# A change to a kernel

A Trainium2 kernel in raw Bass. Each change is traced through the code before it is run; then its result is given, and at the end why.

## The inputs

From the reference program:

~~~python
D_MODEL = 1024
BATCH = 1
SEQ = 512
DEPTH = 2
GRID_W = 64
CTX_LEN = 256
N_MIXERS = 2
N_FNET_LAYERS = (DEPTH + 1) // 2
N_RWKV_LAYERS = DEPTH // 2
N_VRES_LAYERS = N_RWKV_LAYERS - 1
FNET_GROUPS = 4
FNET_GROUP_DIM = D_MODEL // FNET_GROUPS
HEAD_SIZE = 64
N_HEADS = D_MODEL // HEAD_SIZE
D_DECAY_LORA = 64
D_AAA_LORA = 64
D_MV_LORA = 32
D_GATE_LORA = 128
N_DIRS = 2
N_EXPERTS = 16
D_EXPERT = 1024
CAPACITY_FACTOR = 2
NORM_EPS = 1e-6
LNX_EPS = 64e-5
HEAD_DIM = 64
N_GROUP_HEADS = 4
GROUP_WIDTH = N_GROUP_HEADS * HEAD_DIM
MIX_WIDTH = 4 * GROUP_WIDTH
MLA_Q_RANK = 256
MLA_KV_RANK = 128
MLA_NOPE = 64
MLA_ROPE = 32
MLA_V = 64
SWA_KV_HEADS = 2
SWA_WINDOW = 128
IDX_HEADS = 8
IDX_DIM = 32
DSA_TOPK = 256
FOX_HEADS = 4
D_FF = 4 * D_MODEL
ROPE_THETA = 10000.0
Q_BLOCK = 128
EPS = 1e-6
IN_WIDTH = sum(IN_SPLITS)
_drawn_inputs = setup_inputs
def setup_inputs(seed=0):
    out = dict(first_inputs(seed))
    for name, value in second_inputs(seed + 1).items():
        if name != "x":
            out[name + "_2"] = value
    return out
def setup_inputs(seed=0):
    import zlib
    import numpy as np
    out = dict(_drawn_inputs(seed))
    spreads = {}
    factors = {'ada_b': 3.033,
     'fnet_bo': 7.535,
     'rw_w1': 3.38,
     'rw_w2': 3.361,
     'rw_lnx_b': 8.0,
     'mla_q_norm_2': 8.0,
     'mla_kv_norm_2': 5.794,
     'swa_sinks_2': 8.0,
     'fox_b_f_2': 3.88}
    for name, (base, spread) in spreads.items():
        noise = np.random.default_rng([zlib.crc32(name.encode()), seed]).standard_normal(out[name].shape)
        drawn = base * np.exp(spread * noise) if base else spread * noise
        out[name] = __import__('jax').numpy.asarray(drawn.astype(out[name].dtype))
    for name, factor in factors.items():
        out[name] = (out[name] * factor).astype(out[name].dtype)
    return out
~~~

## The kernel

This version passes the check below. Parts that the changes do not touch are left out, as marked.

~~~python
import concourse.bass as bass
from concourse import mybir
from contextlib import ExitStack, contextmanager
import itertools
import math
import numpy as np
D = 1024
KT = D // 128
NX, NC = 512, 256
NE = 16
CAPX, CAPC = 2 * NX // NE, 2 * NC // NE
FILL = CAPX + CAPC
HALF = 512
RING = 3
ADA_SLABS, FNET_SLABS, EXPERT_SLABS, RWKV_SLABS, LAYER_SLABS = 12, 3, 6, 9, 24
# ... lines 16 to 20 left out
HEADS = 4
# ... lines 22 to 26 left out
_n = 0
# ... lines 28 to 33 left out
_n = 0
# ... lines 35 to 42 left out
_n = 0
# ... lines 44 to 48 left out
FN = {}
_n = 0
for _name, _w in [("C", 2 * 129), ("S", 2 * 128), ("cx", 2 * 257), ("cc", 129), ("sx", 2 * 255), ("sc", 127), ("alt", 386), ("w128", 1024)]:
    FN[_name] = (_n, _n + _w)
# ... lines 53 to 60 left out
RK_PE, RK_DVE, RK_ACT, RK_POOL = [], [], [], []
LV_DVE, LV_ACT, LV_POOL = [], [], []
# ... lines 63 to 94 left out
    _k, _rest = _name[0], _name[1:]
# ... lines 96 to 106 left out
    elif _k in ("bc", "y"):
# ... lines 108 to 113 left out
        _d, _l, _g = _rest
# ... lines 115 to 135 left out
AT_PE, AT_DVE, AT_ACT = [], [], []
# ... lines 137 to 166 left out
    _k = _name[0]
# ... lines 168 to 178 left out
class Steps:
    def __init__(self, order):
        self.order, self.last = order, 0
    def next(self, *name):
        at = place_in(self.order, name)
        n, self.last = at - self.last, at
        assert n > 0, name
        return n
    def one(self, *name):
        n = self.next(*name)
        assert n == 1, name
        return n
    def rest(self):
        n, self.last = len(self.order) - self.last, 0
        return n
# ... lines 194 to 197 left out
    def at(self, more=0):
        v = self.n + more
        for i, per in self.loops:
            v = i * per + v
        return v
# ... lines 203 to 207 left out
EX_DVE = {
    True: ["hid0", "putc", "hid1", "ys0", "ys1",
           "sx0", "sx1", "sx2", "sx3", "sc0", "sx4", "sx5", "sx6", "sx7", "sc1"],
# ... lines 211 to 218 stand in the diff
    True: {
# ... lines 220 to 238 left out
def place_in(order, name):
    return order.index(name) + 1
# ... lines 241 to 244 left out
        self.bank, self.width = 0, 8
        self.doubled = False
        self.first = False
    def add(self, name):
        self.t[name].n += 1
        return 1
    def next(self, name):
        self.t[name].n += 1
        return self.t[name].at()
    def first_bank(self):
        self.bank = 0
        return self.t["filled"].at()
# ... lines 257 to 260 left out
    def next_bank(self):
        self.bank += 1
        return self.K.banks[(self.bank - 1) % self.width]
# ... lines 264 to 266 left out
    def slot(self):
        name = self.source()
        return self.t[name].n % RING + (RING if name == "more" else 0)
    def landed(self):
        turn = self.t[self.source()]
        v = 16 * (turn.n // RING + 1)
        for i, per in turn.loops:
            v = i * (16 * per // RING) + v
        return v
    def next_slab(self):
        at = self.slot()
        self.t[self.source()].n += 1
        return (self.K.first_ring if self.first else self.K.ring)[at]
    @contextmanager
    def loop(self, name, turns):
        first = {k: t.n for k, t in self.t.items()}
        with self.eng.Fori(0, turns) as i:
            for k, t in self.t.items():
                t.loops.append((i, PER.get(name, {}).get(k, 0)))
            yield i
            for k, t in self.t.items():
                t.loops.pop()
                got = t.n - first[k]
                if got and got != PER.get(name, {}).get(k, 0):
                    self.K.wrong.add((name, k, got))
                if got:
                    t.n = first[k] + PER.get(name, {}).get(k, 0) * turns
def build(nc, slabs_d, vecs_d, tabs1_d, tabs2_d, aux_d, lora_d, x_d, ctx_d, out_d, kv_d):
# ... lines 295 to 299 left out
    with stack:
        def sb(name, shape):
            return stack.enter_context(nc.sbuf_tensor(name, shape, f32))
        def sem(name):
            return stack.enter_context(nc.semaphore(name))
        ring = [sb(f"ring{s}", [128, KT, HALF]) for s in range(RING)]
        resx, resc = sb("resx", [128, KT, NX]), sb("resc", [128, KT, NC])
        hx, hc = sb("hx", [128, KT, NX]), sb("hc", [128, KT, NC])
        vecs, tabs1 = sb("vecs_sb", [128, NVEC]), sb("tabs1_sb", [128, NTAB1])
        mod = sb("mod", [128, 2, 6, KT, 2])
        mods = mod[:, :, :, :, :].rearrange("p l j k c -> p (l j k) c")
        cell = sb("cell", [1, 1])[:, :]
        tiny = sb("tiny", [128, 1])[:, :]
        work = sb("work", [128, WORK])
        PB = stack.enter_context(nc.psum_tensor("bank", [128, 8, 512], f32))
        P = [PB[:, i, :] for i in range(8)]
        slab_loaded = [sem(f"slab_loaded{s}") for s in range(2 * RING)]
# ... lines 317 to 320 left out
        norm_dve, norm_act, norm_pe, norm_pool = (sem(n) for n in ("norm_dve", "norm_act", "norm_pe", "norm_pool"))
        final_squared, gain_squared, final_added, final_summed = (sem(n) for n in ("final_squared", "gain_squared", "final_added", "final_summed"))
        squares_added, early_added = sem("squares_added"), sem("early_added")
        late_summed, late_copied, late_turned, late_placed, late_ready = (sem(n) for n in ("late_summed", "late_copied", "late_turned", "late_placed", "late_ready"))
        mix_filled, mix_drained = sem("mix_filled"), sem("mix_drained")
        ff_pe, ff_act, ff_drained, ff_made, ff_pool, ff_turned = (sem(n) for n in ("ff_pe", "ff_act", "ff_drained", "ff_made", "ff_pool", "ff_turned"))
# ... lines 327 to 332 stand in the diff
        asked, answered, tables_loaded, aux_loaded, stored = (sem(n) for n in ("asked", "answered", "tables_loaded", "aux_loaded", "stored"))
# ... lines 334 to 336 left out
        def vec(name):
            return vecs[:, VEC[name][0]:VEC[name][1]]
# ... lines 339 to 348 left out
        def flat(t):
            return t[:, :, :].rearrange("p a b -> p (a b)")
        ident, ones, headones = tab("ident"), tab("ones"), tab("headones")
# ... lines 352 to 354 left out
        norm_g = vec("norm_g").rearrange("p (l j k) -> p l j k", l=2, j=2)
        mixes = vec("mix").rearrange("p (j k) -> p j k", j=6)
        rwp = vec("rwp").rearrange("p (q j) -> p q j", q=KT + 1)
        router = vec("router").rearrange("p (l k e) -> p l k e", l=2, k=KT)
        layer2 = vec("layer2").rearrange("p (l j) -> p l j", l=2)
        segx = (resx, hx, NX, 0)
        segc = (resc, hc, NC, 1)
        sqx, sqc = cut(work, 0, KT, NX), cut(work, KT * NX, KT, NC)
        rstd = cut(work, KT * (NX + NC), NX + NC)
# ... lines 364 to 370 stand in the diff
        AO, o = cut(work, o, 3, 4 * 128), o + 12 * 128
# ... lines 372 to 375 left out
        w128, o = cut(work, o, D), o + D
        assert o <= 16384
        ux, uc = cut(work, 16384, KT, NX), cut(work, 16384 + KT * NX, KT, NC)
        wsum = [cut(work, 16384 + 4096 * q, 8, HALF) for q in range(2)]
        o = 16384 + 8192
        nyq, o = cut(work, o, KT, 2), o + 2 * KT
        ghalf, o = cut(work, o, KT, 2), o + 2 * KT
        ngate, o = cut(work, o, KT, 2), o + 2 * KT
# ... lines 384 to 393 left out
        slot, o = cut(work, o, 768), o + 768
# ... lines 395 to 406 left out
        index = stack.enter_context(nc.sbuf_tensor("index", [128, 2], mybir.dt.uint32))
# ... lines 408 to 413 left out
        best, best_place = slot[0:48, 0:CAPX], slot[0:48, CAPX:2 * CAPX]
        places_x, gates_x, places_c, gates_c = (slot[:, 2 * CAPX + NE // 2 * q:2 * CAPX + NE // 2 * (q + 1)] for q in range(4))
        before = KT * (NX + NC) + NX + NC
        wide_router, before = cut(work, before, 2, KT, 32), before + 2 * KT * 32
        logit_shift, before = cut(work, before, 6, NE), before + 6 * NE
        less_shift, before = work[0:NE, before:before + 2], before + 2
        token_root, before = cut(work, before, 6), before + 6
# ... lines 421 to 432 left out
        used = o
# ... lines 434 to 523 left out
        S, o = cut(work, o, HEADS, NX), o + HEADS * NX
# ... lines 525 to 561 left out
        spread, o = cut(tabs1, o, 256), o + 256
# ... lines 563 to 572 left out
        lows, sums, esink = ([cut(hcf, o + at + HEADS * j, HEADS) for j in range(2)] for at in (0, 8, 16))
# ... lines 574 to 598 left out
        def ex_count(order, l, i, name, first=0):
# ... lines 600 to 608 left out
        def ex_bank(l, name):
            return P[EX_BANK[l == 0][name][0]]
# ... lines 611 to 616 stand in the diff
        def wide(what, half):
            if what == "r":
# ... lines 619 to 622 left out
        def rk_done(engine, p, *name):
            order = {"pe": RK_PE, "dve": RK_DVE, "act": RK_ACT, "pool": RK_POOL}[engine]
            return {"pe": rk_pe, "dve": rk_dve, "act": rk_act, "pool": rk_pool}[engine], rk_count(order, p, name)
        def lv_done(engine, p, *name):
            order = {"lvd": LV_DVE, "lva": LV_ACT, "lvp": LV_POOL}[engine]
# ... lines 628 to 648 left out
        lv_dve, lv_act, lv_pool = (sem(n) for n in ("lv_dve", "lv_act", "lv_pool"))
        block = stack.enter_context(nc.Block())
        @block.sync
# ... lines 652 to 659 stand in the diff
                at = n % (2 * RING)
                sp.dma_start(K.ring[at].rearrange("p a b -> p (a b)") if at >= RING else flat(ring[at]), slabs_d[first]).then_inc(slab_loaded[at], 16)
            def load_first(n, first):
                at = (n - ADA_SLABS - FNET_SLABS) % (2 * RING)
                sp.dma_start(K.first_ring[at].rearrange("p a b -> p (a b)") if at > RING else flat(K.first_ring[at]), slabs_d[first]).then_inc(slab_loaded[at], 16)
            def single(first, last, apart):
                for n in range(first, last):
                    sp.wait_ge(slab_used, n + 1 - apart)
                    load(n + RING)
            def experts(l, first, apart):
                others = {1: ("act", "g0"), 3: ("dve", "hid0"), 5: ("act", "g1"), 7: ("dve", "hid1"), 10: ("dve", "ys0"), 11: ("dve", "ys1")}
                def pair(i, last=False):
                    by_pe = 0
                    for q in range(12):
                        if q in others:
                            engine, step = others[q]
# ... lines 676 to 688 left out
            for n in range(RING):
                load(n)
            e0 = ADA_SLABS + FNET_SLABS + LATE_SLABS
            m0 = e0 + NE * EXPERT_SLABS
# ... lines 693 to 703 stand in the diff
            sp.wait_ge(*rt_done("dve", "rows"))
            sp.dma_start(token_places, tabs1_d[:, TAB1["places"][0]:TAB1["places"][1]]).then_inc(places_loaded, 16)
            for n in range(f0, e0):
                sp.wait_ge(slab_used, n + 1)
# ... lines 708 to 750 left out
        def _(pe):
            me = Side(pe, K)
            t = me.t
            def mm(out, lhsT, rhs, k, n):
                return pe.matmul(out, lhsT, rhs, start=(k == 0), stop=(k == n - 1))
            def square_sum(k, parts):
                pe.wait_ge(norm_act, me.next("na"))
                for sq, b, n in parts:
                    m = mm(b[:, 0:n], ones, sq[:, k, 0:n], k, KT)
                if k == KT - 1:
                    m.then_inc(norm_pe, me.add("np"))
# ... lines 762 to 772 left out
            def kept_warm(b, n, width=512):
                for _ in range(n):
                    pe.matmul(b[:, 0:width], ident, tabs1[:, 0:width], start=True, stop=True)
# ... lines 776 to 786 left out
            def dense(segs, first=None, again=None):
# ... lines 788 to 799 left out
                pe.drain().then_inc(slab_used, 1)
            def dense_summed(segs, parts, n):
                for half in range(2):
                    dense(segs, again=(norm_dve, me.t["nd"].at(1)))
# ... lines 804 to 820 stand in the diff
                bank, q = (P[4], n) if n < 4 else (P[5], n - 4) if n < 6 else (P[2], n - 6) if n < 10 else (P[4], n - 10)
                for k in range(KT):
                    for g in range(4):
                        m = mm(bank[32 * g:32 * g + 32, 128 * q:128 * q + 128], cs[:, k, :], w[:, k, 128 * g:128 * g + 128], k, KT)
                if n in (3, 5, 9, 11):
                    m.then_inc(late_summed, 1)
                pe.drain().then_inc(slab_used, 1)
            def late_rows_turned(part):
                b, first, count = late_parts[part]
# ... lines 830 to 859 stand in the diff
                        pe.wait_ge(drained, me.reused())
                    b = me.next_bank()
                    name, wide_ = ("S", 128) if part is AO else ("C", 129)
                    for q in range(2):
                        for k in range(2):
# ... lines 865 to 867 left out
                            if i == 4:
# ... lines 869 to 875 stand in the diff
                mm(b[0:n, 0:257], of(AN)[0:2, :], fn("alt")[0:2, 0:257], 0, 3)
# ... lines 877 to 880 left out
            for g in range(4):
                for part in range(2):
# ... lines 883 to 887 left out
                    else:
                        mm(b[:, 0:255], AO[:, 0, 128 * g:128 * g + 128], fn("sx", 0, 255), 0, 2)
                        mm(b[:, 0:255], AO[0:127, 1, 128 * g:128 * g + 128], fn("sx", 1, 255)[0:127, :], 1, 2)
# ... lines 891 to 901 stand in the diff
            def raw_logits(tiles):
                pe.wait_ge(norm_dve, me.t["nd"].at(max(tiles) + 1))
                for h, b, n, j in ((resx, P[4], NX, 0), (resc, P[5], NC, 1)):
                    for k in tiles:
# ... lines 906 to 912 stand in the diff
                    for j in range(2):
                        m = mm(P[5][:, 16 + NE * j:16 + NE * j + NE], less_shift[:, j:j + 1].to_broadcast([NE, 128]), ident[0:NE, 0:NE], 0, 1)
                    m.then_inc(rt_pe, rt.one("spread"))
                if f == 6:
# ... lines 917 to 923 stand in the diff
                    b = me.next_bank()
                    n = 386 if part == 0 else 382
# ... lines 926 to 932 stand in the diff
            added_squares(1, [(sqx, P[6], NX), (sqc, P[7], NC)])
            raw_logits(range(4, KT)).then_inc(rt_pe, rt.one("raw"))
# ... lines 935 to 937 left out
            def first_routing():
# ... lines 939 to 976 left out
                def spread(b, at, rows, count, table, places):
# ... lines 978 to 982 left out
                spread(P[7], 0, of_x, CAPX, best_place, x_places)
                spread(P[7], 32, of_c, CAPC, best_place, c_places).then_inc(rt_pe, rt.one("index"))
                spread(P[6], 8, of_x, CAPX, best, x_places)
# ... lines 986 to 992 stand in the diff
                else:
# ... lines 994 to 1726 left out
        def _(act):
            me = Side(act, K)
            t = me.t
            def tile_square(k, segs, wait=True):
                if wait:
                    act.wait_ge(norm_dve, me.next("nd"))
                for res, sq in segs:
                    m = act.activation(sq[:, k, :], res[:, k, :], ACT.Square)
                m.then_inc(norm_act, me.add("na"))
            def tile_squares(segs, wait=True):
                for k in range(KT):
                    tile_square(k, segs, wait)
            def root(root, parts):
                act.wait_ge(norm_pe, me.next("np"))
                at = 0
                for b, n in parts:
                    act.activation(root[:, at:at + n], b[:, 0:n], ACT.Ln, bias=tiny, scale=1.0 / D)
                    at += n
                act.drain()
                act.activation(root[:, 0:at], root[:, 0:at], ACT.Exp, scale=-0.5).then_inc(norm_act, me.add("na"))
            def shifts(segs, l, which):
                for k in range(KT):
                    act.wait_ge(norm_dve, me.next("nd"))
                    for h, j in segs:
# ... lines 1751 to 1773 stand in the diff
                act.wait_ge(late_summed, summed)
                act.activation(late[first // LATE_SLABS][:, first % LATE_SLABS:first % LATE_SLABS + n, :].rearrange("p a b -> p (a b)"), bank[:, 0:128 * n], ACT.Copy).then_inc(late_copied, 1)
            def first_routing():
                rt = Steps(RT_ACT)
# ... lines 1778 to 2172 left out
        def _(v):
            me = Side(v, K)
            t = me.t
            def pass_on():
                v.memset(cell, 0.0)
            def tt(out, a, b, op):
                v.tensor_tensor(out, a, b, op)
            def ts(out, a, s1, op0, s2=None, op1=None):
                if op1 is None:
                    v.tensor_scalar(out, a, s1, None, op0)
                else:
                    v.tensor_scalar(out, a, s1, s2, op0, op1)
            def stt(out, a, s, b, op0, op1):
                v.scalar_tensor_tensor(out, a, s, b, op0, op1)
            def bc(x, *shape):
                return x.to_broadcast(list(shape))
# ... lines 2189 to 2191 left out
            def scaled(segs, root, gain):
                for k in range(KT):
# ... lines 2194 to 2197 left out
                    m.then_inc(norm_dve, me.add("nd"))
            def modulated(l, which):
                return lambda k, j: mod[:, l, 3 * which + 1, k, j:j + 1]
# ... lines 2201 to 2235 stand in the diff
            tt(nyq, nyq, mod[:, 0, 0, :, :], ALU.add)
# ... lines 2237 to 2249 stand in the diff
                    b = me.next_bank()
                    w = 256 if part is AO else 258
# ... lines 2252 to 2257 stand in the diff
                    v.wait_ge(filled, me.next("filled"))
                    b = me.next_bank()
                    v.tensor_copy(dst[:, g, :], b[:, 0:n]).then_inc(drained, 1)
            v.wait_ge(filled, me.next("filled"))
            v.tensor_copy(FM[0:4, :], me.next_bank()[0:4, 0:386]).then_inc(drained, 1)
# ... lines 2263 to 2268 stand in the diff
            for f in range(KT):
                if f == 4:
                    v.wait_ge(*rt_done("pe", "spread"))
# ... lines 2272 to 2274 left out
                for part in range(2):
                    v.wait_ge(filled, me.next("filled"))
                    b = me.next_bank()
                    for res, n, j, at in ((resx, NX, 0, 0), (resc, NC, 1, (257, 255)[part])):
                        half = n // 2
                        first, last = res[:, f, part:half + 1 - part], res[:, f, n - 1:half:-1]
                        near = b[:, at:at + half + 1 - 2 * part]
                        far = near[:, 1:half] if part == 0 else near
# ... lines 2283 to 2293 left out
                v.tensor_tensor(expert_strips[:, NX:768], P[5][:, 0:NC], rstd[:, NX:768], ALU.mult).then_inc(rt_dve, rt.one("rows"))
# ... lines 2295 to 2300 left out
                v.tensor_tensor(aff, aff, bc(amax.unsqueeze(2), 128, 6, NE), ALU.subtract).then_inc(rt_dve, rt.one("less"))
# ... lines 2302 to 2306 left out
                v.tensor_tensor(aff, aff, bc(amax.unsqueeze(2), 128, 6, NE), ALU.mult).then_inc(rt_dve, rt.one("soft"))
# ... lines 2308 to 2320 left out
                v.tensor_copy(best_place[32:48, 0:CAPC], best_index[32:48, 0:CAPC]).then_inc(rt_dve, rt.one("best"))
                v.wait_ge(*rt_done("pe", "index"))
                v.tensor_copy(index_x[:, :], P[7][:, 0:8])
                v.tensor_scalar(index_c[:, :], P[7][0:2 * CAPC, 32:40], float(NX), None, ALU.add).then_inc(rt_dve, rt.one("index"))
# ... lines 2325 to 2329 left out
                v.tensor_copy(index_kept[:, :], P[6][0:CAPX, 16:16 + NE]).then_inc(rt_dve, rt.one("tables"))
# ... lines 2331 to 2613 left out
                v.tensor_tensor(Bc[d][:, cs_, :], p3, bc(ETd[d][:, cs_].unsqueeze(2), 128, GC, CH), ALU.mult).then_inc(rk_dve, rk.one("bc", d, b))
# ... lines 2615 to 2731 left out
                v.scalar_tensor_tensor(resx[:, f, :], b[:, :], mod[:, 1, 2, f, 0:1], resx[:, f, :], ALU.mult, ALU.add).then_inc(norm_dve, me.add("nd"))
# ... lines 2733 to 2752 left out
            with me.loop("layer", 2) as l:
# ... lines 2754 to 2821 left out
                v.drain().then_inc(asked, me.add("asked"))
                ts(sink, pv[:, 19:23], -1.0, ALU.mult)
                v.drain()
# ... lines 2825 to 2831 stand in the diff
                tt(lf, VT[:, :, TM_W - 4:TM_W], bc(pv[:, 23:27].unsqueeze(1), 128, 4, 4), ALU.add)
# ... lines 2833 to 2901 left out
                    v.tensor_tensor(resx[:, f, :], resx[:, f, :], b[:, :], ALU.add).then_inc(norm_dve, me.add("nd"))
# ... lines 2903 to 2935 left out
                for c in range(2):
# ... lines 2937 to 2949 left out
                    for j in range(4):
                        near, far = slice(0, 256), slice(256, 512)
# ... lines 2952 to 2958 left out
            scaled([(resx, hx, NX, 0)], rstd2, lambda k, j: vec("final2")[:, k:k + 1])
        @block.gpsimd
# ... lines 2961 to 2986 stand in the diff
                        pool.drain()
                    pool.wait_ge(norm_act, me.t["na"].at(k + 1))
# ... lines 2989 to 3025 left out
                pool.tensor_tensor(rows, rows, vec("ada_b")[:, first:first + n].unsqueeze(2).to_broadcast([128, n, 2]), ALU.add)
# ... lines 3027 to 3095 left out
                    pool.tensor_tensor(s3, a["a11"], a["a21"], ALU.subtract).then_inc(ff_pool, 1)
                    pool.tensor_tensor(s1, a["a21"], a["a22"], ALU.add).then_inc(ff_pool, 1)
                    pool.drain()
                    pool.tensor_tensor(s2, s1, a["a11"], ALU.subtract).then_inc(ff_pool, 1)
# ... lines 3100 to 3175 left out
        half = d // 2
# ... lines 3177 to 3196 left out
        lo = FN[name][0]
        for j, at in enumerate(range(0, a.shape[0], 128)):
# ... lines 3199 to 3204 left out
    for name, T, at in (("x", 512, 0), ("c", 256, 257)):
        half = T // 2
# ... lines 3207 to 3212 left out
def lay_out(i):
# ... lines 3214 to 3218 left out
    def add(w):
        nonlocal n
        k, cols = w.shape
        for c in range(0, cols, 512):
            part = w[:, c:c + 512]
            slabs[n].reshape(128, 8, 512)[:, 0:k // 128, 0:part.shape[1]] = part.reshape(k // 128, 128, -1).transpose(1, 0, 2)
            n += 1
    def moe(l):
        nonlocal n
        for e in range(0, NE, 2):
# ... lines 3229 to 3237 left out
                halves("moe_wu", h)
            first = n
# ... lines 3240 to 3252 stand in the diff
    add(np.concatenate([g["rw_w1"][0, 0], g["rw_w1"][0, 1], g["rw_a1"][0, 1], g["rw_a1"][0, 0], g["rw_g1"][0]], 1))
# ... lines 3254 to 3266 left out
    order = np.concatenate([dv[128:], cw, df, cqi, np.zeros(116, int), np.tile(cki, 4), acq, ackv, np.tile(akr, 4), bk, bq[swap],
# ... lines 3268 to 3296 left out
        "ada_b": tiles(g["ada_b"]), "norm_g": tiles(g["norm_g"]), "fnet_bo": tiles(g["fnet_bo"]),
# ... lines 3298 to 3322 left out
~~~

## The check

Each version is built for the chip and then run in the instruction-level simulator with its race detector on. The run must end, and the outputs must be finite and agree with the reference within bounds. A version can fail by a data race, a semaphore race, a deadlock, NaN or inf, wrong values, a read of memory that it has not written, or a refusal by the build. The simulator fills memory that was never written with NaN and refuses most reads of bytes that still belong to an earlier tile.

## Change 1, to the kernel above

~~~diff
--- before.py
+++ after.py
@@ -211,8 +211,12 @@
     False: ["xs0", "xs1", "putx", "hid0", "hid1", "ys0", "ys1"] + [f"sx{_f}" for _f in range(8)],
 }
 XS_BANK = {"xs0": 2, "xs1": 3, "xsc0": 0, "xsc1": 1}
+AD_PE = [("sums",)] + [(_n, _g) for _g in range(3) for _n in ("summed", "turned")]
+AD_DVE = [("context",)] + [("added", _k) for _k in range(4)] + [("folded",)] + [("mod", _g) for _g in range(3)]
+AD_ACT = [("copied", _g) for _g in range(3)]
+FRONT = ["a0", "a1", "a2", "a3", "a4", "a5", "w0", "w1", "a6", "a7", "a8", "a9", "tables", "a10", "a11"]
 RT_PE = [(_n,) for _n in ("shift", "spread", "raw", "root", "logits", "gates", "index", "tables")]
-RT_DVE = [(_n,) for _n in ("router", "shift", "spread", "rows", "less", "soft", "best", "index", "tables")]
+RT_DVE = [(_n,) for _n in ("shift", "router", "spread", "rows", "less", "soft", "best", "index", "tables")]
 RT_ACT = [(_n,) for _n in ("root", "exp")]
 EX_ACT = ["g0", "g1", "T0", "T1"]
 EX_BANK = {
@@ -327,6 +331,7 @@
         tok_filled, tok_drained, rows_stored = (sem(n) for n in ("tok_filled", "tok_drained", "rows_stored"))
         scattered, rows_back = (sem(n) for n in ("scattered", "rows_back"))
         gathered, pool_steps = (sem(n) for n in ("gathered", "pool_steps"))
+        ad_pe, ad_dve, ad_act, x_loaded, context_loaded, waves_loaded = (sem(n) for n in ("ad_pe", "ad_dve", "ad_act", "x_loaded", "context_loaded", "waves_loaded"))
         rt_pe, rt_dve, rt_act, places_loaded = (sem(n) for n in ("rt_pe", "rt_dve", "rt_act", "places_loaded"))
         xs_filled, xs_drained, xs_drained_act = (sem(n) for n in ("xs_filled", "xs_drained", "xs_drained_act"))
         slab_used, filled, drained, fed, mix_used = (sem(n) for n in ("slab_used", "filled", "drained", "fed", "mix_used"))
@@ -364,7 +369,8 @@
         sqx0, sqc0 = cut(work, 8192, KT, NX), cut(work, 8192 + KT * NX, KT, NC)
         sqx3 = cut(work, 8192, KT, NX)
         gate_bias = cut(work, WORK - 2 * KT, KT, 2)
-        adarow = work[:, 0:ADA_SLABS * 128]
+        waves = work[:, 0:FN["S"][1]]
+        adarow = work[:, 1024:1024 + ADA_SLABS * 128]
         cs = cut(work, WORK - 2 * KT - KT * 32, KT, 32)
         o = 8192
         AE, o = cut(work, o, 3, 4 * 129), o + 12 * 129
@@ -611,6 +617,9 @@
         def rt_done(engine, name):
             order, count = {"pe": (RT_PE, rt_pe), "dve": (RT_DVE, rt_dve), "act": (RT_ACT, rt_act)}[engine]
             return count, place_in(order, (name,))
+        def ad_done(engine, *name):
+            order, count = {"pe": (AD_PE, ad_pe), "dve": (AD_DVE, ad_dve), "act": (AD_ACT, ad_act)}[engine]
+            return count, place_in(order, name)
         MIX = {"w": 1, "a": 4, "g": 5, "k": 2, "v": 3, "r": 0}
         LORA = [(0, NC, NX, "w"), (1, 0, NC, "w"), (2, NC, NX, "a"), (3, 0, NC, "a"), (4, NC, NX, "g")]
         WIDE = [(what, half) for what in "kvr" for half in range(2)]
@@ -652,8 +661,9 @@
         def _(sp):
             sp.dma_start(vecs[:, :], vecs_d).then_inc(tables_loaded, 16)
             sp.dma_start(tabs1[:, :], tabs1_d[:, 0:NTAB1]).then_inc(tables_loaded, 16)
-            sp.dma_start(resx[:, :, :], x_d.rearrange("(k p) t -> p k t", p=128)).then_inc(tables_loaded, 16)
-            sp.dma_start(resc[:, :, :], ctx_d.rearrange("(k p) t -> p k t", p=128)).then_inc(tables_loaded, 16)
+            sp.dma_start(resx[:, :, :], x_d.rearrange("(k p) t -> p k t", p=128)).then_inc(x_loaded, 16)
+            sp.dma_start(resc[:, :, :], ctx_d.rearrange("(k p) t -> p k t", p=128)).then_inc(context_loaded, 16)
+            sp.dma_start(waves, slabs_d[FRONT.index("tables")][:, 0:FN["S"][1]]).then_inc(waves_loaded, 16)
             def load(n, first=None):
                 sp.dma_start(flat(ring[n % RING]), slabs_d[n] if first is None else slabs_d[first]).then_inc(slab_loaded[n % RING], 16)
             def load_six(n, first):
@@ -693,11 +703,22 @@
             r0 = m0 + LATEST_SLABS
             e1 = r0 + RWKV_SLABS
             l0 = e1 + NE * EXPERT_SLABS
-            single(0, ADA_SLABS, 0)
             f0 = ADA_SLABS + FNET_SLABS
+            used = 0
+            for n in range(f0 - RING):
+                if FRONT[n] in ("w0", "w1"):
+                    sp.wait_ge(norm_pool, 2 + int(FRONT[n][1]))
+                else:
+                    used += 1
+                    sp.wait_ge(slab_used, used)
+                load(n + RING)
             sp.wait_ge(*rt_done("pe", "shift"))
             load_first(f0 + RING, f0 + RING)
-            single(ADA_SLABS, f0, 0)
+            sp.wait_ge(norm_pool, 4)
+            for n in range(f0 - RING, f0):
+                used += 1
+                sp.wait_ge(slab_used, used)
+                load(n + RING)
             sp.wait_ge(*rt_done("pe", "raw"))
             load_first(f0 + RING + 1, f0 + RING + 1)
             load_first(f0 + RING + 2, f0 + RING + 2)
@@ -804,17 +825,26 @@
                 added_squares(n, parts)
                 last_squares([KT - 1], parts)
                 kept_warm(P[1], 1 if n > 2 else 2)
-            pe.wait_ge(tables_loaded, 64)
-            pe.wait_ge(answered, 1)
-            pe.wait_ge(fed, me.next("fed"))
+            ad = Steps(AD_PE)
+            pe.wait_ge(tables_loaded, 32)
+            kept_warm(P[0], 6)
             def ada_slab(n):
                 pe.wait_ge(slab_loaded[me.slot()], me.landed())
                 w = me.next_slab()
+                q = n % 4
                 for k in range(KT):
                     for g in range(4):
-                        m = mm(P[n][32 * g:32 * g + 32, 0:128], cs[:, k, :], w[:, k, 128 * g:128 * g + 128], k, KT)
-                m.then_inc(filled, me.add("filled"))
+                        m = mm(P[7][32 * g:32 * g + 32, 128 * q:128 * q + 128], cs[:, k, :], w[:, k, 128 * g:128 * g + 128], k, KT)
+                if q == 3:
+                    m.then_inc(ad_pe, ad.one("summed", n // 4))
                 pe.drain().then_inc(slab_used, 1)
+            def ada_turned(g):
+                pe.wait_ge(*ad_done("act", "copied", g))
+                if g:
+                    pe.wait_ge(*ad_done("dve", "mod", g - 1))
+                for q in range(4):
+                    m = pe.transpose(P[6][:, 128 * q:128 * q + 128], adarow[:, (4 * g + q) * 128:(4 * g + q + 1) * 128], ident)
+                m.then_inc(ad_pe, ad.one("turned", g))
             def late_slab(n):
                 pe.wait_ge(slab_loaded[me.slot()], me.landed())
                 w = me.next_slab()
@@ -830,30 +860,29 @@
                 for q in range(count):
                     m = pe.transpose(b[:, 128 * q:128 * q + 128], late[(first + q) // LATE_SLABS][:, (first + q) % LATE_SLABS, :], ident)
                 m.then_inc(late_turned, 1)
-            for n in range(RING):
+            pe.wait_ge(*ad_done("dve", "context"))
+            for k in range(4):
+                mm(P[5][:, 0:NC], ones, sqc0[:, k, :], k, 4)
+            for k in range(4):
+                pe.wait_ge(*ad_done("dve", "added", k))
+                m = mm(P[4][:, :], ones, sqx0[:, k, :], k, 4)
+            m.then_inc(ad_pe, ad.one("sums"))
+            me.t["na"].n += 1 + 2 * KT
+            me.t["nd"].n += KT
+            pe.wait_ge(answered, 1)
+            pe.wait_ge(fed, me.next("fed"))
+            for n in range(4):
                 ada_slab(n)
-            for k in range(KT):
-                square_sum(k, [(sqx0, P[6], NX), (sqc0, P[7], NC)])
-            me.t["na"].n += 1 + KT
-            me.t["nd"].n += KT
-            with me.loop("ada", ADA_SLABS // RING - 1):
-                for n in range(RING):
-                    pe.wait_ge(drained, me.t["filled"].at(1 - RING))
-                    ada_slab(n)
-            pe.wait_ge(fed, me.next("fed"))
-            pe.wait_ge(drained, me.first_bank())
-            for n in range(0, ADA_SLABS, 4):
-                b = me.next_bank()
-                for q in range(4):
-                    m = pe.transpose(b[:, 128 * q:128 * q + 128], adarow[:, (n + q) * 128:(n + q + 1) * 128], ident)
-                m.then_inc(filled, me.add("filled"))
-            pe.wait_ge(drained, me.first_bank())
-            pe.wait_ge(slab_loaded[me.slot()], me.landed())
-            w = me.next_slab()
-            wf = w[:, :, :].rearrange("p a b -> p (a b)")
+                if n < 3:
+                    kept_warm(P[0], 2)
+            ada_turned(0)
+            me.first_bank()
+            me.width = 6
+            pe.wait_ge(waves_loaded, 16)
             def fn(name, a=None, n=None):
                 lo, hi = FN[name]
-                return wf[:, lo:hi] if a is None else wf[:, lo + a * n:lo + (a + 1) * n]
+                whole = waves if name in "CS" else tables
+                return whole[:, lo:hi] if a is None else whole[:, lo + a * n:lo + (a + 1) * n]
             for pair in range(2):
                 for i, (src, at, n, part, _) in enumerate(FN_TILES):
                     if me.reuses():
@@ -869,7 +898,17 @@
                                 scaled(kt)
                             m = mm(b[0:n, wide_ * q:wide_ * (q + 1)], src[:, kt, at:at + n], fn(name, k, wide_), k, 2)
                     m.then_inc(filled, me.add("filled"))
+                for n in (4, 5) if pair == 0 else ():
+                    ada_slab(n)
+            me.t["slab"].n += 2
+            ada_slab(6)
+            ada_slab(7)
             pe.wait_ge(fed, me.next("fed"))
+            ada_slab(8)
+            ada_turned(1)
+            ada_slab(9)
+            pe.wait_ge(slab_loaded[me.slot()], me.landed())
+            tables = flat(me.next_slab())
             pe.wait_ge(drained, me.first_bank())
             def even(b, of):
                 n = 128 if of(AE[:, 0, :]).free_size() == 128 else 4
@@ -891,11 +930,16 @@
                         mm(b[:, 255:382], AO[0:127, 2, 128 * g:128 * g + 128], fn("sc")[0:127, :], 0, 1).then_inc(filled, me.add("filled"))
             pe.wait_ge(drained, me.reused())
             even(me.next_bank(), lambda a: a.rearrange("p (g f) -> p g f", g=4)[:, :, 128])
+            pe.drain().then_inc(slab_used, 1)
+            ada_slab(10)
+            ada_slab(11)
             rt = Steps(RT_PE)
             pe.wait_ge(drained, me.t["filled"].at(-3))
+            pe.wait_ge(*ad_done("dve", "mod", 1))
             for k in range(KT):
                 m = mm(P[5][0:NE, 0:2], router[:, 0, k, :], mod[:, 0, 3, k, :], k, KT)
             m.then_inc(rt_pe, rt.one("shift"))
+            ada_turned(2)
             pe.wait_ge(fed, me.next("fed"))
             pe.wait_ge(drained, me.first_bank())
             me.width = 4
@@ -906,7 +950,6 @@
                         s = 32 * (k % 4)
                         m = pe.matmul(b[s:s + 32, 0:n], wide_router[:, j, k, :], h[:, k, :], start=(k < 4), stop=(k >= 4))
                 return m
-            me.t["slab"].n += 2
             for f in range(KT):
                 if f == 2:
                     pe.wait_ge(*rt_done("dve", "shift"))
@@ -917,7 +960,7 @@
                     pe.wait_ge(*rt_done("dve", "spread"))
                     raw_logits(range(4))
                 if f % 4 == 0:
-                    pe.wait_ge(norm_pool, 3 + f // 4)
+                    pe.wait_ge(norm_pool, 4)
                 for part in range(2):
                     if me.reuses():
                         pe.wait_ge(drained, me.reused())
@@ -926,7 +969,7 @@
                     for g in range(4):
                         m = mm(b[:, 0:n], wsum[part][:, 4 * (f // 4) + g, 128 * (f % 4):128 * (f % 4) + 128], (FE, FO)[part][:, g, :], g, 5 - part)
                         if f == 4 and part == 1 and g == 0:
-                            m.then_inc(slab_used, 3)
+                            m.then_inc(slab_used, 2)
                     if part == 0:
                         m = mm(b[:, 0:n], w128[0:4, 128 * f:128 * f + 128], FM[0:4, :], 4, 5)
                     m.then_inc(filled, me.add("filled"))
@@ -986,7 +1029,7 @@
                 spread(P[6], 40, of_c, CAPC, best, c_places)
                 mm(P[6][0:CAPX, 16:16 + NE], best_place[of_x, :], ident[of_x, of_x], 0, 1).then_inc(rt_pe, rt.one("tables"))
                 pe.wait_ge(tok_drained, 12)
-                kept_warm(P[1], 12)
+                kept_warm(P[1], 4)
             def moe(l, ctx):
                 if ctx:
                     first_routing()
@@ -1751,23 +1794,37 @@
                         m = act.activation(h[:, k, :], h[:, k, :], ACT.Identity, bias=mod[:, l, 3 * which, k, j:j + 1])
                     m.then_inc(norm_act, me.add("na"))
             both = [(resx, sqx), (resc, sqc)]
-            act.wait_ge(tables_loaded, 64)
+            act.wait_ge(tables_loaded, 32)
             act.wait_ge(fed, 1)
             act.activation(cs[:, :, 0:2], vec("c").rearrange("p (k j) -> p k j", j=2), ACT.Silu)
             act.drain().then_inc(answered, me.add("answered"))
             act.preload_act_table_set("natural_log_exp_and_others")
-            tile_squares([(resx, sqx0), (resc, sqc0)], wait=False)
-            root(rstd, [(P[6], NX), (P[7], NC)])
-            act.wait_ge(norm_pool, 2)
-            act.wait_ge(asked, me.next("asked"))
+            ad = Steps(AD_ACT)
+            def ada_copied(g):
+                act.wait_ge(*ad_done("pe", "summed", g))
+                act.activation(adarow[:, 512 * g:512 * g + 512], P[7][:, :], ACT.Copy).then_inc(ad_act, ad.one("copied", g))
+            act.wait_ge(x_loaded, 16)
+            for k in range(4):
+                for half in range(2):
+                    tile_square(k + 4 * half, [(resx, sqx0)], wait=False)
+            act.wait_ge(*ad_done("pe", "sums"))
+            for at, b, n in ((0, P[4], NX), (NX, P[5], NC)):
+                act.activation(rstd[:, at:at + n], b[:, 0:n], ACT.Ln, bias=tiny, scale=1.0 / D)
+            act.drain()
+            act.activation(rstd[:, :], rstd[:, :], ACT.Exp, scale=-0.5).then_inc(norm_act, me.add("na"))
+            ada_copied(0)
+            act.wait_ge(*ad_done("dve", "mod", 0))
             for k in range(KT):
                 act.activation(hx[:, k, 0:256], hx[:, k, 0:256], ACT.Identity, bias=mod[:, 0, 0, k, 0:1], scale=ghalf[:, k, 0:1])
                 act.activation(hx[:, k, 257:512], hx[:, k, 257:512], ACT.Copy, scale=ghalf[:, k, 0:1]).then_inc(norm_act, me.add("na"))
             me.t["nd"].n += KT
+            ada_copied(1)
+            act.wait_ge(asked, me.next("asked"))
             for k in range(KT):
                 act.activation(resx[:, k, :], resx[:, k, :], ACT.Identity, bias=gate_bias[:, k, 0:1])
                 act.activation(resc[:, k, :], resc[:, k, :], ACT.Identity, bias=gate_bias[:, k, 1:2])
             act.drain().then_inc(answered, me.add("answered"))
+            ada_copied(2)
             tile_squares(both)
             root(rstd, [(P[6], NX), (P[7], NC)])
             def late_copy(bank, first, n, summed):
@@ -2201,35 +2258,39 @@
             v.memset(cs, 0.0)
             v.memset(tiny, 1e-6)
             v.drain().then_inc(fed, me.add("fed"))
-            v.wait_ge(tables_loaded, 64)
             t["answered"].n += 1
-            for n in range(RING):
-                v.wait_ge(filled, me.next("filled"))
-                v.tensor_copy(adarow[:, n * 128:(n + 1) * 128], P[n][:, 0:128])
-                v.drain().then_inc(drained, 1)
-            with me.loop("ada", ADA_SLABS // RING - 1) as i:
-                for n in range(RING):
-                    v.wait_ge(filled, me.next("filled"))
-                    pass_on()
-                    v.tensor_copy(adarow[:, bass.ds((i + 1) * (RING * 128) + n * 128, 128)], P[n][:, 0:128])
-                    v.drain().then_inc(drained, 1)
-            v.drain().then_inc(fed, me.add("fed"))
-            me.first_bank()
-            for n in range(0, ADA_SLABS, 4):
-                v.wait_ge(filled, me.next("filled"))
-                b = me.next_bank()
-                tt(mods[:, 4 * n:4 * n + 16, :], b[:, :].rearrange("p (q r) -> p q r", r=32)[:, :, 0:2],
-                   bc(vec("ada_b")[:, 4 * n:4 * n + 16].unsqueeze(2), 128, 16, 2), ALU.add)
-                v.drain().then_inc(drained, 1)
-            for j in range(2):
+            ad = Steps(AD_DVE)
+            v.wait_ge(context_loaded, 16)
+            tt(sqc0, resc[:, :, :], resc[:, :, :], ALU.mult)
+            v.drain()
+            v.tensor_tensor(sqc0[:, 0:4, :], sqc0[:, 0:4, :], sqc0[:, 4:8, :], ALU.add).then_inc(ad_dve, ad.one("context"))
+            for k in range(4):
+                v.wait_ge(norm_act, 2 * k + 2)
+                v.tensor_tensor(sqx0[:, k, :], sqx0[:, k, :], sqx0[:, k + 4, :], ALU.add).then_inc(ad_dve, ad.one("added", k))
+            v.wait_ge(norm_act, KT + 1)
+            tt(ux, resx[:, :, :], bc(rstd[:, 0:NX].unsqueeze(1), 128, KT, NX), ALU.mult)
+            v.drain()
+            half = NX // 2
+            near, far = ux[:, :, 1:half], ux[:, :, NX - 1:half:-1]
+            tt(hx[:, :, 1:half], near, far, ALU.add)
+            tt(hx[:, :, half + 1:NX], near, far, ALU.subtract)
+            tt(hx[:, :, 0:1], ux[:, :, 0:1], ux[:, :, 0:1], ALU.add)
+            v.tensor_tensor(nyq[:, :, 0:1], ux[:, :, half:half + 1], ux[:, :, half:half + 1], ALU.add).then_inc(ad_dve, ad.one("folded"))
+            def modulation(g):
+                v.wait_ge(*ad_done("pe", "turned", g))
+                v.wait_ge(tables_loaded, 32)
+                tt(mods[:, 16 * g:16 * g + 16, :], P[6][:, :].rearrange("p (q r) -> p q r", r=32)[:, :, 0:2],
+                   bc(vec("ada_b")[:, 16 * g:16 * g + 16].unsqueeze(2), 128, 16, 2), ALU.add)
+                v.drain()
+            def gained(j):
                 m = mod[:, 0, 3 * j + 1, :, :]
-                stt(m, m, 1.0, bc(norm_g[:, 0, j, :].unsqueeze(2), 128, KT, 2), ALU.add, ALU.mult)
+                return v.scalar_tensor_tensor(m, m, 1.0, bc(norm_g[:, 0, j, :].unsqueeze(2), 128, KT, 2), ALU.add, ALU.mult)
+            modulation(0)
+            gained(0)
             v.drain()
-            tt(gate_bias, bc(vec("fnet_bo").unsqueeze(2), 128, KT, 2), mod[:, 0, 2, :, :], ALU.mult)
-            ts(ngate, mod[:, 0, 2, :, :], -1.0, ALU.mult)
-            ts(ghalf, mod[:, 0, 1, :, :], 0.5, ALU.mult)
-            v.drain().then_inc(asked, me.add("asked"))
-            v.wait_ge(norm_pool, 2)
+            v.tensor_scalar(ghalf, mod[:, 0, 1, :, :], 0.5, None, ALU.mult).then_inc(ad_dve, ad.one("mod", 0))
+            v.drain()
+            v.wait_ge(norm_pool, 1)
             me.t["na"].n += 1 + 2 * KT
             tt(nyq, nyq, ghalf, ALU.mult)
             v.drain()
@@ -2237,13 +2298,8 @@
             for k in range(KT):
                 v.tensor_scalar(hc[:, k, 0:128], hc[:, k, 0:128], ghalf[:, k, 1:2], mod[:, 0, 0, k, 1:2], ALU.mult, ALU.add)
                 v.tensor_scalar(hc[:, k, 129:256], hc[:, k, 129:256], ghalf[:, k, 1:2], None, ALU.mult).then_inc(norm_dve, me.add("nd"))
-            rt = Steps(RT_DVE)
-            v.memset(wide_router[:, :, :, :], 0.0)
-            v.drain()
-            for j in range(2):
-                m = v.tensor_tensor(wide_router[:, j, :, 0:NE], router[:, 0, :, :], bc(mod[:, 0, 4, :, j:j + 1], 128, KT, NE), ALU.mult)
-            m.then_inc(rt_dve, rt.one("router"))
             me.first_bank()
+            me.width = 6
             for pair in range(2):
                 for _, _, n, part, j in FN_TILES:
                     v.wait_ge(filled, me.next("filled"))
@@ -2252,6 +2308,12 @@
                     dst = part[0:n, w * pair:w * pair + w] if j is None else part[0:n, j, w * pair:w * pair + w]
                     v.tensor_copy(dst, b[0:n, 0:w]).then_inc(drained, 1)
             v.drain().then_inc(fed, me.add("fed"))
+            modulation(1)
+            tt(gate_bias, bc(vec("fnet_bo").unsqueeze(2), 128, KT, 2), mod[:, 0, 2, :, :], ALU.mult)
+            v.tensor_scalar(ngate, mod[:, 0, 2, :, :], -1.0, None, ALU.mult).then_inc(ad_dve, ad.one("mod", 1))
+            v.drain().then_inc(asked, me.add("asked"))
+            rt = Steps(RT_DVE)
+            v.memset(wide_router[:, :, :, :], 0.0)
             me.first_bank()
             for g in range(4):
                 for dst, n in ((FE, 386), (FO, 382)):
@@ -2263,6 +2325,12 @@
             v.drain().then_inc(fed, me.add("fed"))
             v.wait_ge(*rt_done("pe", "shift"))
             v.tensor_copy(less_shift, P[5][0:NE, 0:2]).then_inc(rt_dve, rt.one("shift"))
+            modulation(2)
+            gained(1).then_inc(ad_dve, ad.one("mod", 2))
+            v.drain()
+            for j in range(2):
+                m = v.tensor_tensor(wide_router[:, j, :, 0:NE], router[:, 0, :, :], bc(mod[:, 0, 4, :, j:j + 1], 128, KT, NE), ALU.mult)
+            m.then_inc(rt_dve, rt.one("router"))
             me.first_bank()
             me.width = 4
             v.wait_ge(answered, me.next("answered"))
@@ -2825,7 +2893,7 @@
                 segs = [(resx, hx, NX, 0)]
                 rooted()
                 scaled(segs, rstd2, lambda k, j: pv[:, k:k + 1])
-                v.wait_ge(tables_loaded, 80)
+                v.wait_ge(tables_loaded, 48)
                 taken("cqi0", ("x", "cqi0"))
                 taken("cqi1", ("x", "cqi1"))
                 v.wait_ge(*at_done("act", l, "vtb", 1))
@@ -2961,26 +3029,26 @@
         def _(pool):
             me = Side(pool, K)
             pool.wait_ge(norm_act, KT + 1)
-            for res, u, n, at in ((resx, ux, NX, 0), (resc, uc, NC, NX)):
-                pool.tensor_tensor(u, res[:, :, :], rstd[:, at:at + n].unsqueeze(1).to_broadcast([128, KT, n]), ALU.mult)
+            pool.tensor_tensor(uc, resc[:, :, :], rstd[:, NX:NX + NC].unsqueeze(1).to_broadcast([128, KT, NC]), ALU.mult)
             pool.drain()
-            for u, h, n, j in ((ux, hx, NX, 0), (uc, hc, NC, 1)):
-                half = n // 2
-                near, far = u[:, :, 1:half], u[:, :, n - 1:half:-1]
-                pool.tensor_tensor(h[:, :, 1:half], near, far, ALU.add)
-                pool.tensor_tensor(h[:, :, half + 1:n], near, far, ALU.subtract)
-                pool.tensor_tensor(h[:, :, 0:1], u[:, :, 0:1], u[:, :, 0:1], ALU.add)
-                pool.tensor_tensor(nyq[:, :, j:j + 1], u[:, :, half:half + 1], u[:, :, half:half + 1], ALU.add).then_inc(norm_pool, 1)
+            half = NC // 2
+            near, far = uc[:, :, 1:half], uc[:, :, NC - 1:half:-1]
+            pool.tensor_tensor(hc[:, :, 1:half], near, far, ALU.add)
+            pool.tensor_tensor(hc[:, :, half + 1:NC], near, far, ALU.subtract)
+            pool.tensor_tensor(hc[:, :, 0:1], uc[:, :, 0:1], uc[:, :, 0:1], ALU.add)
+            pool.tensor_tensor(nyq[:, :, 1:2], uc[:, :, half:half + 1], uc[:, :, half:half + 1], ALU.add).then_inc(norm_pool, 1)
             pool.drain()
-            me.t["slab"].n = ADA_SLABS
-            pool.wait_ge(slab_loaded[me.slot()], me.landed())
-            pool.tensor_copy(w128[0:4, :], flat(me.next_slab())[0:4, FN["w128"][0]:FN["w128"][1]])
-            pool.wait_ge(norm_dve, KT)
+            pool.wait_ge(*ad_done("dve", "folded"))
+            me.t["slab"].n = FRONT.index("w0")
             for half in range(2):
                 pool.wait_ge(slab_loaded[me.slot()], me.landed())
                 w = me.next_slab()
                 pool.tensor_tensor(wsum[0][:, 4 * half:4 * half + 4, :], w[:, 0:4, :], w[:, 4:8, :], ALU.add)
-                pool.tensor_tensor(wsum[1][:, 4 * half:4 * half + 4, :], w[:, 0:4, :], w[:, 4:8, :], ALU.subtract).then_inc(norm_pool, 1)
+                pool.tensor_tensor(wsum[1][:, 4 * half:4 * half + 4, :], w[:, 0:4, :], w[:, 4:8, :], ALU.subtract)
+                pool.drain().then_inc(norm_pool, 1)
+            me.t["slab"].n = FRONT.index("tables")
+            pool.wait_ge(slab_loaded[me.slot()], me.landed())
+            pool.tensor_copy(w128[0:4, :], flat(me.next_slab())[0:4, FN["w128"][0]:FN["w128"][1]]).then_inc(norm_pool, 1)
             def squares_summed(tiles, parts):
                 for k in tiles:
                     if k > 1:
@@ -3240,13 +3308,15 @@
             halves("moe_wd", 0)
             halves("moe_wd", 1)
             slabs[[first + 1, first + 2]] = slabs[[first + 2, first + 1]]
-    add(g["ada_w"][0])
+    add(g["ada_w"][0][:, 0:6 * HALF])
     wo = g["fnet_wo"][0].reshape(4, 256, D)
+    far = np.concatenate([np.zeros((4, 1, D), f), wo[:, 255:128:-1]], 1)
+    add(np.concatenate([wo[:, 0:128].reshape(512, D), far.reshape(512, D)], 0))
+    add(g["ada_w"][0][:, 6 * HALF:10 * HALF])
     slabs[n] = fnet
     slabs[n][0:4, FN["w128"][0]:FN["w128"][1]] = wo[:, 128]
-    far = np.concatenate([np.zeros((4, 1, D), f), wo[:, 255:128:-1]], 1)
     n += 1
-    add(np.concatenate([wo[:, 0:128].reshape(512, D), far.reshape(512, D)], 0))
+    add(g["ada_w"][0][:, 10 * HALF:])
     add(g["ada_w"][1][:, 0:LATE_SLABS * HALF])
     moe(0)
     add(g["ada_w"][1][:, LATE_SLABS * HALF:])
~~~

### Trace

1. The hunks, in order.
 - Order lists: `AD_PE`, `AD_DVE`, `AD_ACT`, `FRONT`; `RT_DVE` puts "shift" before "router".
 - New semaphores `ad_pe`, `ad_dve`, `ad_act`, `x_loaded`, `context_loaded`, `waves_loaded`.
 - `waves` is work columns 0:514 and `adarow` moves to 1024:2560.
 - `ad_done` is a lookup helper.
 - Sync: separate semaphores for x and ctx, a waves DMA, a front loop over 12 loads, then three loads after `norm_pool` 4.
 - PE: `ada_slab` sums into P[7], `ada_turned` transposes into P[6], the first sums go to P[4] and P[5], and the ada slabs are spread among the FNet tiles, which have width 6.
 - PE: the tables slab stays at place 12; `slab_used` increments go from 3 to 2; `norm_pool` is awaited at 4; warming falls from 12 to 4.
 - ACT: eight squares, the root, three `ada_copied` reads of P[7].
 - DVE: context squares, adds, the x fold, `modulation(g)` from P[6], the router scaling later.
 - DVE layer loop: `tables_loaded` 80 becomes 48.
 - Pool: only the context fold, the weight sums, the `w128` copy.
 - `lay_out` reorders the slabs.

2. Do slab places and slots agree? `FRONT` has a0–a5 at 0–5, w0 and w1 at 6 and 7, a6–a9 at 8–11, tables at 12, a10 and a11 at 13 and 14. PE takes 0–3, then 4 and 5, then `me.t["slab"].n += 2` gives 8, then 8–11, 12, 13, 14, ending at 15. Pool sets 6, takes two, then sets 12. `lay_out` adds 6 ada slabs, a 1024-wide sum (two slabs), 4 ada slabs, fnet, 2 ada slabs. All three agree.

3. Do the `slab_used` counts agree? The front loop waits 1–6 for n=0–5, `norm_pool` 2 and 3 for n=6 and 7, and 7–10 for n=8–11. It then waits 11, 12 and 13. PE gives 6 by a5, 10 by a9, 11 at `pe.drain().then_inc(slab_used, 1)` after the tables, and 13 after a11. `m.then_inc(slab_used, 2)` brings 15, so `sp.wait_ge(slab_used, n + 1)` at n=15 still means the first late slab.

4. Can Sync and PE wait on each other? Sync waits for "shift" after loading place 14, which needs only `slab_used` 10. PE reaches "shift" after places 13 and 14, both already requested. Load 9 into w0's slot needs `norm_pool` 2; Pool gets there after "folded", which needs no ada slab. No cycle appears here.

5. The first statistics. ACT squares tiles in the order 0, 4, 1, 5, 2, 6, 3, 7, so `2 * k + 2` is 2, 4, 6, 8 and covers the pair k, k+4. PE waits "context" and then "added" per k; "sums" follows. ACT reads P[4] and P[5] and raises `norm_act` to 9, which is `KT + 1`, awaited by DVE and Pool. `resc` reaches Pool through context_loaded, "context", "sums" and the Exp. This chain is complete.

6. Do FNet tiles overwrite P[4] or P[5] while ACT reads them? `ada_turned(0)` waits "copied" 0 on ACT. ACT is strict FIFO by the Trainium skill's TensorE page, and that copy stands behind both Ln reads and a drain. Tiles come after `ada_turned(0)`, so the reads are over.

7. The fold on DVE and the wsum overlap. `ux` is 16384:20480 and `uc` 20480:22528, both under `wsum`. Pool waits "folded" before writing `wsum`, and its own `uc` reads are closed by `pool.drain()`. `nyq` halves come from DVE (column 0) and Pool (column 1); DVE waits `norm_pool` 1 before the multiply. `hx` reaches ACT through "mod" 0, after the fold and drains.

8. P[6]: group g's transposes wait "mod" g-1 when `if g:` holds, and DVE reads P[6] only after "turned" g. For g=1 the wait is "mod" 0, for g=2 "mod" 1. DVE's read and PE's next write alternate properly.

9. P[7] is now one bank shared by three groups. `q = n % 4` gives slabs 0–3 columns 0:512, slabs 4–7 the same columns, slabs 8–11 the same again. ACT reads the whole bank: `act.activation(adarow[:, 512 * g:512 * g + 512], P[7][:, :], ACT.Copy)` after "summed" g. Inside `ada_slab` the only wait is `slab_loaded`, so protection must come from a wait on "copied" g before the next group's first slab.
 - Group 0 to 1: `ada_turned(0)` waits "copied" 0 and precedes `ada_slab(4)`. Ordered.
 - Group 1 to 2: the PE stream is `ada_slab(6)`, `ada_slab(7)` (raises "summed" 1), `pe.wait_ge(fed, me.next("fed"))`, `ada_slab(8)`, and only then `ada_turned(1)`, whose first line waits "copied" 1.

10. Does something else order `ada_slab(8)` after the ACT copy of group 1? The `fed` value is 2, raised by DVE after its tile copies. Those wait `filled`, which PE raised before slab 6; DVE waits nothing from "copied" 1 there. The slab 8 load (place 11's predecessor, place 10) is issued at n=7 after `norm_pool` 3, a Pool event that depends on "folded" and slabs. The drains on PE finish PE work only.

11. Could an ACT `norm_act` count help? The `norm_act` increments PE uses for the `hx` tiles come from ACT's `hx` loop, which stands before `ada_copied(1)`. ACT's copy itself begins only after slab 7 completes. So slab 8's matmuls write P[7] columns 0:128 in all four quadrants while the copy of columns 0:512 is free to run or even to start later. With fed already reached and the slab loaded, they follow slab 7 at once. PE also clears nothing that protects data: the first k overwrites with `start`.

12. Consequence: the Trainium skill's PSUM page says a TensorE write and a ScalarE read on one bank and quadrant at the same time collide with no arbitration, and the reader mostly gets wrong data. Even without overlap in time, the order is unenforced, and a late copy would take slab 8's columns as group 1.

13. Group 2's end: `ada_slab(11)` raises "summed" 2; `ada_turned(2)` waits "copied" 2 after "shift". ACT reaches it after `asked`, raised by DVE after `modulation(1)`. "shift" waits "mod" 1. No cycle. Next uses of P[6] and P[7], by `added_squares`, come after that "copied" wait on PE.

14. Remaining places. `wide_router` is scaled after "mod" 2 and raises "router" after "shift", matching the new `RT_DVE`. `waves` at 0:514 and `adarow` at 1024:2560 do not meet `rstd` at 6144. `tables_loaded` drops by the 32 moved away, 64 to 32 and 80 to 48. The full contents of `first_ring` are left out and are not judged.

15. Weighing: counts, slots and the waits for groups 0 and 2 hold. One fault stands and holds on every schedule as a missing order: `ada_slab(8)` writes P[7] with no wait on "copied" 1 while ACT reads P[7]. Wrong values could follow, but the race detector should meet the unordered PSUM access first. The forecast is a data race on bank 7.

Verdict before the run: it fails with a data race (chance of passing: 4 in 100).

### Result

The version failed with a data race.

~~~text
PsumBankConflict: PSUM bank conflict (core 0): PE WRITE(bank) and the earlier Activation READ(bank) both use PSUM bank 7, partitions 0-31, and nothing orders them: the earlier instruction is Activation instruction #30 and engine PE is only synchronized with Activation instructions through #29.
Prior Instruction I-15537 : ACT Activation wait:S[ad_pe]>=4 out=[dt.float32@work_set+1536:[[25344, 128], [1, 512]]] in=[dt.float32@bank_set+3584:[[4096, 128], [1, 512]], 0, 1, 0] func=ActivationFunctionType.Copy  update:S[ad_act]++1
Current Instruction I-992 :  PE Matmult wait:S[slab_loaded1]>=64 out=[dt.float32@bank_set+3584:[[4096, 32], [1, 128]]] in=[dt.float32@ring1_set:[[4096, 128], [1, 128]], dt.float32@work_set+25072:[[25344, 128], [1, 32]]] start_tensor_calc=True stop_tensor_calc=False tile_size=(128, 32) tile_position=(0, 0) 
~~~

## Trying a fix

Steps 9 to 11 found this fault. ACT #30, waiting `ad_pe` 4 ("summed" 1), is `ada_copied(1)`; the PE matmul waiting `slab_loaded1` 64 is `ada_slab(8)` at place 10. The repair must put the "copied" 1 wait first; `ada_turned(1)` already carries it.

~~~diff
--- before.py
+++ after.py
@@ -905,6 +905,6 @@
             ada_slab(7)
             pe.wait_ge(fed, me.next("fed"))
+            ada_turned(1)
             ada_slab(8)
-            ada_turned(1)
             ada_slab(9)
             pe.wait_ge(slab_loaded[me.slot()], me.landed())
~~~

PE now waits for ACT's group 1 copy before any group 2 matmul enters P[7], as groups 0 and 1 already do. The copy needs only "summed" 1 and earlier ACT work, so no cycle arises. The order in `AD_PE`, the slab places and the `slab_used` counts stay as they were. The remaining risk is a second fault that this early conflict hid, perhaps in left-out lines. Chance of passing: 82 in 100.

The patched version passed the check.

The pass confirms the ordering and shows no second fault; the patched version was not run on a chip. The patch cures the fault: slab 8's matmuls can no longer overlap ACT's copy. By the code, a bare wait on "copied" 1 before `ada_slab(8)` would serve too; it was not run. The forecast's "as groups 0 and 1 already do" is false for group 0, whose matmuls follow no earlier copy; group 1's wait on group 0's copy.

## Why change 1 failed

The rule, in the message and on the Trainium skill's PSUM page, is that two engines may not use one bank and quadrant unordered. That page measures an overlapping TensorE write and ScalarE read as an error with mostly wrong data for the reader, so a chip is at risk, though neither version was run on one.

Before the change, slabs went to `P[n]`, DVE copied them out, and PE waited on `drained` before reusing a bank.

The trace in hindsight. Steps 9 to 11 decided it.

One side remark is false. Step 2 says "a 1024-wide sum (two slabs)"; `lay_out` adds `np.concatenate`, and the sums are made on Pool. Step 4's "needs only `slab_used` 10" leaves out that Sync has also waited `norm_pool` 2 and 3 by then; that count implies both, since place 11 is loaded after them.

Step 11's `norm_act` link rests on partly left-out tile code; the message's own account of what PE is synchronized with supports it.

To carry over. When several groups of matmuls come to share one PSUM bank and quadrant that another engine copies out, find for each later group the wait, direct or through other waits, that orders it after the previous group's copy, and check that it stands before the group's first matmul rather than just after it.
